# A change to a kernel

A Trainium2 kernel in Tile for eight cores. Each change is traced through the code before it is run; then its result is given, and at the end why.

## The inputs

From the reference program:

~~~python
D_MODEL = 1024
BATCH = 1
SEQ = 512
DEPTH = 1
GRID_W = 64
CTX_LEN = 256
EPS = 1e-6
ROPE_THETA = 10000.0
V_HEAD_DIM = 128
QK_NOPE_DIM = 128
QK_ROPE_DIM = 64
Q_LORA_RANK = 256
KV_LORA_RANK = 256
MLA_HEADS = D_MODEL // (2 * V_HEAD_DIM)
MLA_WIDTH = MLA_HEADS * V_HEAD_DIM
QK_HEAD_DIM = QK_NOPE_DIM + QK_ROPE_DIM
Q_BLOCK = 128
HGRN_KEY_DIM = 128
HGRN_VAL_DIM = 128
HGRN_HEADS = D_MODEL // (2 * HGRN_VAL_DIM)
HGRN_WIDTH = HGRN_HEADS * HGRN_KEY_DIM
CHUNK = 64
MIX_WIDTH = MLA_WIDTH + HGRN_HEADS * HGRN_VAL_DIM
IN_SIZES = (Q_LORA_RANK, KV_LORA_RANK, QK_ROPE_DIM,
            HGRN_WIDTH, HGRN_WIDTH, HGRN_WIDTH, HGRN_WIDTH, HGRN_WIDTH)
IN_COLS = sum(IN_SIZES)
D_FF = -(-8 * D_MODEL // (3 * 256)) * 256
kernel_name = "hymba_mla_hgrn2_dit_block"
_drawn_inputs = setup_float32
def setup_float32(seed: int = 0) -> dict:
    key = jax.random.key(0)
    ks = jax.random.split(key, 24)
    def nrm(k, shape, scale):
        return jax.random.normal(k, shape, jnp.float32) * scale
    def gain(k, shape):
        return 1.0 + nrm(k, shape, 0.05)
    return {
        "x": nrm(ks[0], (BATCH, SEQ, D_MODEL), 1.0),
        "c": nrm(ks[1], (BATCH, D_MODEL), 1.0),
        "ctx": nrm(ks[2], (BATCH, CTX_LEN, D_MODEL), 1.0),
        "c_ctx": nrm(ks[3], (D_MODEL,), 1.0),
        "w_mod": nrm(ks[4], (DEPTH, D_MODEL, 6 * D_MODEL), 0.5 * D_MODEL ** -0.5),
        "b_mod": nrm(ks[5], (DEPTH, 6 * D_MODEL), 0.02),
        "g_norm_mix": gain(ks[6], (DEPTH, D_MODEL)),
        "g_norm_ffn": gain(ks[7], (DEPTH, D_MODEL)),
        "w_in": nrm(ks[8], (DEPTH, D_MODEL, IN_COLS), D_MODEL ** -0.5),
        "g_q_norm": gain(ks[9], (DEPTH, Q_LORA_RANK)),
        "w_uq": nrm(ks[10], (DEPTH, Q_LORA_RANK, MLA_HEADS * QK_HEAD_DIM), Q_LORA_RANK ** -0.5),
        "g_kv_norm": gain(ks[11], (DEPTH, KV_LORA_RANK)),
        "w_ukv": nrm(ks[12], (DEPTH, KV_LORA_RANK, MLA_HEADS * (QK_NOPE_DIM + V_HEAD_DIM)), KV_LORA_RANK ** -0.5),
        "lb_fwd": nrm(ks[13], (DEPTH + 1, HGRN_WIDTH), 0.1),
        "lb_bwd": nrm(ks[14], (DEPTH + 1, HGRN_WIDTH), 0.1),
        "g_hgrn_norm": gain(ks[15], (DEPTH, HGRN_VAL_DIM)),
        "w_out": nrm(ks[16], (DEPTH, MIX_WIDTH, D_MODEL), MIX_WIDTH ** -0.5),
        "w_gate": nrm(ks[17], (DEPTH, D_MODEL, D_FF), D_MODEL ** -0.5),
        "w_up": nrm(ks[18], (DEPTH, D_MODEL, D_FF), D_MODEL ** -0.5),
        "w_down": nrm(ks[19], (DEPTH, D_FF, D_MODEL), D_FF ** -0.5),
        "g_final": gain(ks[20], (D_MODEL,)),
    }
def setup_float32(seed=0):
    import zlib
    import numpy as np
    out = dict(_drawn_inputs(seed))
    spreads = {}
    factors = {'ctx': 5.502,
     'c_ctx': 2.919,
     'g_norm_mix': 3.839,
     'g_norm_ffn': 3.576,
     'g_q_norm': 8.0,
     'w_uq': 3.214,
     'g_kv_norm': 8.0,
     'lb_fwd': 7.306,
     'lb_bwd': 7.534,
     'g_hgrn_norm': 7.772}
    for name, (base, spread) in spreads.items():
        noise = np.random.default_rng([zlib.crc32(name.encode()), seed]).standard_normal(out[name].shape)
        drawn = base * np.exp(spread * noise) if base else spread * noise
        out[name] = __import__('jax').numpy.asarray(drawn.astype(out[name].dtype))
    for name, factor in factors.items():
        out[name] = (out[name] * factor).astype(out[name].dtype)
    return out
def setup_inputs():
    return {k: jnp.asarray(v).astype(jnp.bfloat16) for k, v in setup_float32(0).items()}
~~~

## The kernel

This version passes the check below. Parts that the changes do not touch are left out, as marked.

~~~python
import numpy as np
import concourse.bass as bass
from concourse import mybir
from concourse.masks import make_identity
AF = mybir.ActivationFunctionType
ALU = mybir.AluOpType
AX = mybir.AxisListType
BF = mybir.dt.bfloat16
H16 = mybir.dt.float16
F32 = mybir.dt.float32
G8 = [list(range(8))]
CORES = ("core_a", "core_b", "hbm")
PAIRS = ("core_a", "core_b")
def input_shard_spec():
    return {
        "x": (None, PAIRS, None),
        "ctx": (None, PAIRS, None),
        "c": (None, CORES),
        "c_ctx": (CORES,),
        "w_mod": (None, CORES, None),
        "w_gate": (None, None, CORES),
        "w_up": (None, None, CORES),
        "w_down": (None, CORES, None),
    }
# ... lines 25 to 55 left out
def kernel(tc, ins, outs):
    nc = tc.nc
    E = mybir.EngineType
    with tc.manual_schedule(engines={E.SP, E.PE, E.Activation, E.DVE, E.Pool}):
        _kernel(tc, nc, ins, outs)
def _kernel(tc, nc, ins, outs):
    V, A, P, T, SP = nc.vector, nc.scalar, nc.gpsimd, nc.tensor, nc.sync
    x, ctx = ins["x"][0], ins["ctx"][0]
    w_mod, w_in = ins["w_mod"][0], ins["w_in"][0]
    def after(inst, *deps):
        for dep in deps:
            if dep is not None:
                tc.add_manual_dep(
                    inst.ins, dep.ins.name,
                    mybir.DependencyInfo(mybir.DependencyClass.Sync, mybir.DependencyReason.DATA),
                    reason="load order")
        return inst
    with tc.sbuf_pool(name="sb", bufs=1) as sb, tc.psum_pool(name="ps", bufs=1) as psp:
        TAGS = {"wo": "wh", "fa": "wh", "wga": "wml", "wup": "wm1", "wdn": "msgh", "yr00": "rcvh", "yr01": "rcv",
                "yp00": "wm2", "yp01": "wg", "yp10": "xl", "yr10": "msg", "yr11": "xsq", "fx": "hf"}
        def S(shape, dt, name):
            if name in TAGS.values():
                return sb.tile(shape, dt, name=name, tag=name)
            return sb.tile(shape, dt, name=name, tag=TAGS[name]) if name in TAGS else sb.tile(shape, dt, name=name)
        def P1(name, dt=F32):
            return psp.tile([128, 512 if dt == F32 else 1024], dt, name=name, tag="s", bufs=4)
        def P2(name, tag):
            return psp.tile([128, 1024], F32, name=name, tag=tag)
# ... lines 84 to 94 left out
        V.memset(wsrc[:], 0.0)
        def warm(n):
            junk = P1(f"warm{len(warms)}")
            warms.append(junk)
            for _ in range(n):
                T.matmul(junk[:], wsrc[:, 0:128], wsrc[:], start=True, stop=True)
        warms = []
        WARM1 = 7
        with tc.collective(replica_groups=G8, shared_outs=[t if isinstance(t, bass.AP) else t[:] for t in first], sems=len(first)) as cc:
            sems = iter(cc.sems)
            def gather(out, src, pattern, op="repeat"):
                sem = next(sems)
                inc = cc.remote_dma_broadcast_einops(out, src, remote_sem=sem, **{op: pattern})
                trig = cc.last_trigger
                cc.wait_inc(sem, inc, acquire=[out])
                return trig
# ... lines 111 to 128 left out
            wh = S([128, 4, 8, 256], BF, "wh")
            SP.dma_start(out=wh[:, 0, 0:2], in_=w_in_k[:, 0:2, bass.ds(jj * -1536 + 2112, 256)])
            def load_wh(i):
                return SP.dma_start(out=wh[:, i], in_=w_in_k[:, :, bass.ds(jj * -1536 + (2112 + 256 * i), 256)])
            ident = S([128, 128], BF, "ident")
            make_identity(nc, ident[:])
# ... lines 135 to 162 left out
            V.tensor_tensor(cs[:], cb[:], ce[:], ALU.mult)
            warm(WARM1)
            pm = P1("pm")
            for j in range(16):
                T.matmul(pm[:, 2 * j:2 * j + 2], wm1[:, 128 * j:128 * j + 128], cs[:], start=True, stop=True)
            warm(2)
            psv = P1("psv", BF)
            T.transpose(psv[:, 0:56], sv[0:56, :], ident[0:56, 0:56])
            mown = S([128, 32], F32, "mown")
            mown_done = V.tensor_copy(mown[:], pm[:, 0:32])
            gather(mall[:], mown[:], "R p q -> S p R q")
            tab = S([128, 294], F32, "tab")
            wml = S([128, 8, 576], BF, "wml")
            SP.dma_start(out=wml[:, 0:1, :], in_=w_in_k[:, 0:1, 0:576])
            after(SP.dma_start(out=wh[:, 0, 2:8], in_=w_in_k[:, 2:8, bass.ds(jj * -1536 + 2112, 256)]), mown_done)
            load_wh(1)
            SP.dma_start(out=sv[77:79, :], in_=ins["lb_fwd"][0:2, bass.ds(hd * 128, 128)])
            SP.dma_start(out=sv[79:81, :], in_=ins["lb_bwd"][0:2, bass.ds(hd * 128, 128)])
            load_wh(2)
            SP.dma_start(out=sv[56:64, :], in_=ins["g_norm_ffn"][0].rearrange("(k p) -> k p", p=128))
            SP.dma_start(out=sv[64:72, :], in_=ins["g_final"].rearrange("(k p) -> k p", p=128))
            load_wh(3)
            SP.dma_start(out=sv[72:74, :], in_=ins["g_q_norm"][0].rearrange("(k p) -> k p", p=128))
            SP.dma_start(out=sv[74:76, :], in_=ins["g_kv_norm"][0].rearrange("(k p) -> k p", p=128))
            SP.dma_start(out=wml[:, 1:4, :], in_=w_in_k[:, 1:4, 0:576])
            SP.dma_start(out=sv[76:77, :], in_=ins["g_hgrn_norm"][0:1, :])
            SP.dma_start(out=tab[:], in_=table[bass.ds(pid, 1), :, :].rearrange("o p f -> (o p) f"))
            SP.dma_start(out=wml[:, 4:8, :], in_=w_in_k[:, 4:8, 0:576])
            cosq, sinq = tab[:, 0:64], tab[:, 64:128]
            kcos, mask = tab[:, 128:224], tab[:, 224:288]
            sgn, nsgn, dsel, ndsel, dm1, omd = (tab[:, 288 + i:289 + i] for i in range(6))
            ms1 = S([128, 16, 2], F32, "ms1")
            shm, scm = ms1[:, 0:8, :], ms1[:, 8:16, :]
            am = S([128, 8, 2], F32, "am")
            bT = S([128, 56], F32, "bT")
            def modulation_scalars():
                V.tensor_reduce(ms1[:].rearrange("p j v -> p (j v)"), mall[:].rearrange("p r q -> p q r"), AX.X, ALU.add)
                V.tensor_copy(bT[:], psv[:, 0:56])
                V.tensor_tensor(ms1[:], ms1[:], bT[:, 0:16].unsqueeze(2).to_broadcast([128, 16, 2]), ALU.add)
                V.scalar_tensor_tensor(am[:], scm, 1.0, bT[:, 48:56].unsqueeze(2).to_broadcast([128, 8, 2]),
                                       ALU.add, ALU.mult)
            warm(3)
            xsq = S([128, 1024], BF, "xsq")
            xst = S([128, 2, 3], F32, "xst")
# ... lines 207 to 216 left out
            for v, (n, xs) in enumerate(((128, xl), (64, xc))):
# ... lines 218 to 221 left out
                if v == 1:
                    modulation_scalars()
                    V.tensor_tensor(hf[:, 0:4, 0:128], pxv[0], am[:, 0:4, 0:1].to_broadcast([128, 4, 128]), ALU.mult)
                    warm(2)
                V.tensor_scalar(dg[0:n, v, 0:n], ident[0:n, 0:n], xst[0:n, v, 2:3], None, ALU.mult)
                for k in range(8):
# ... lines 228 to 236 left out
            hm = S([128, 8, 96], H16, "hm")
            A.activation(hm[:, :, 0:64], h[:, :, bass.ds(pp * 64, 64)], AF.Copy)
            A.activation(hm[:, :, 64:96], h[:, :, bass.ds(pp * 32 + 128, 32)], AF.Copy)
            wkp = S([128, 8, 64], BF, "wkp")
            def rope_columns(kk):
                src = wml[:, kk, 512:576]
                for b in range(2):
                    P.tensor_copy(wkp[:, kk].rearrange("p k (a b c) -> p k a b c", a=2, b=2)[:, :, :, b],
                                  src.rearrange("p k (a b c) -> p k a b c", a=2, b=2)[:, :, :, 1 - b])
            gT = S([128, 25], F32, "gT")
            g2T, gfT, ghT = gT[:, 0:8], gT[:, 8:16], gT[:, 20:21]
            lb = S([128, 3], F32, "lb")
            def small_vectors():
                psv2 = P1("psv2", BF)
                T.transpose(psv2[:, 0:81], sv[0:81, :], ident[0:81, 0:81])
                V.tensor_copy(gT[:], psv2[:, 56:81])
                lbt = S([128, 6], F32, "lbt")
                V.tensor_tensor(lbt[:, 0:2], gT[:, 22:25:2], gT[:, 21:24:2], ALU.subtract)
                V.tensor_tensor(lbt[:, 2:3], lbt[:, 1:2], lbt[:, 0:1], ALU.subtract)
                V.scalar_tensor_tensor(lbt[:, 3:4], lbt[:, 2:3], dsel, lbt[:, 0:1], ALU.mult, ALU.add)
                V.tensor_scalar(lbt[:, 3:4], lbt[:, 3:4], 80.0, None, ALU.min)
                A.activation(lbt[:, 4:5], lbt[:, 3:4], AF.Exp)
                V.tensor_scalar(lbt[:, 4:5], lbt[:, 4:5], 1.0, None, ALU.add)
                V.reciprocal(lb[:, 0:1], lbt[:, 4:5])
                V.tensor_scalar(lb[:, 1:2], lb[:, 0:1], -1.0, 1.0, ALU.mult, ALU.add)
                V.tensor_scalar(lb[:, 2:3], lb[:, 0:1], 1.0, -1.0, ALU.mult, ALU.add)
            msgh = S([128, 2, 8, 192], H16, "msgh")
            def evacuate(eng, kind, head, n, src):
                dst = msgh[:, kind].rearrange("p (x h) c -> p x h c", x=2)[:, :, head:head + n, :]
                src = src.unsqueeze(1).to_broadcast([128, 2, n, 192])
                if eng == "A":
                    return A.activation(dst, src, AF.Copy)
                return V.tensor_copy(dst, src)
            def project(ph, c, t0, t1, ks, count, todo):
                for k in ks:
                    for b in range(2):
                        T.matmul(ph[:, 192 * b + t0:192 * b + t1], wh[:, c, k, 128 * b:128 * b + 128],
                                 h[:, k, t0:t1], start=(count == 0), stop=(count == todo - 1))
                        count += 1
# ... lines 276 to 283 left out
                if c == 1:
                    gather(rcvh[:, 0], msgh[:, 0], "R p S c -> S p R c", op="rearrange")
                    rope_columns(slice(0, 4))
            for b in range(2):
                ph = P1(f"ph3{b}")
                for k in range(8):
                    T.matmul(ph[:, 0:192], wh[:, 3, k, 128 * b:128 * b + 128], h[:, k, :],
                             start=(k == 0), stop=(k == 7))
                hg_last = evacuate("VA"[b], 1, 2 + b, 1, ph[:, 0:192].unsqueeze(1))
            hg_send = gather(rcvh[:, 1], msgh[:, 1], "R p S c -> S p R c", op="rearrange")
            rope_columns(slice(4, 8))
            small_vectors()
            wuq = S([128, 2, 768], BF, "wuq")
            after(SP.dma_start(out=wuq[:], in_=ins["w_uq"][0].rearrange("(k p) c -> p k c", p=128)), hg_last)
            wukv = S([128, 2, 1024], BF, "wukv")
            wukv_src = ins["w_ukv"][0].rearrange("(k p) c -> p k c", p=128)
            SP.dma_start(out=wukv[:, :, 0:512], in_=wukv_src[:, :, 0:512])
            SP.dma_start(out=wukv[:, :, 512:1024], in_=wukv_src[:, :, 512:1024])
            wg = S([128, 8, 512], BF, "wg")
            wm2 = S([128, 4096], BF, "wm2")
            for i in range(2):
                SP.dma_start(out=wg[:, 4 * i:4 * i + 4], in_=w_in_k[:, 4 * i:4 * i + 4, 1600:2112])
            xo = S([64, 1024], BF, "xo")
            SP.dma_start(out=xo[:], in_=x[bass.ds(jj * 64, 64), :])
            SP.dma_start(out=wm2[:, 0:2048], in_=w_mod[:, 2048:4096])
            pl = P1("pl")
# ... lines 310 to 329 left out
            fx = S([128, 768], F32, "fx")
            sg = S([128, 768], F32, "sg")
            lgp = S([128, 776], F32, "lgp")
            P.memset(lgp[:, 0:1], 0.0)
            kk_ = S([128, 768], BF, "kk_")
            pieces = (slice(0, 384), slice(384, 768))
            def raw_gates():
                for t0, c0, n, tt in ((0, 0, 128, slice(0, 3)), (384, 0, 128, slice(3, 4)), (512, 128, 64, slice(0, 4))):
                    nt = tt.stop - tt.start
                    V.tensor_scalar(fx[:, t0:t0 + nt * n].rearrange("p (t c) -> p t c", t=nt),
                                    rg[:, bass.ds(dv, 1), tt, c0:c0 + n].rearrange("p o t c -> p (o t) c"), -44.0, None, ALU.max)
            lnf = S([128, 768], F32, "lnf")
            def gates(pc):
                if pc.start:
                    A.activation(fx[:, pc], fx[:, pc], AF.Exp, scale=-1.0)
                A.activation(lgp[:, 1 + pc.start:1 + pc.stop], fx[:, pc], AF.Ln, scale=lb[:, 0:1], bias=1.0)
                A.activation(lnf[:, pc], fx[:, pc], AF.Ln, bias=1.0)
            def keys(pc):
                A.activation(sg[:, pc], lnf[:, pc], AF.Exp, scale=-1.0)
            c31 = fb[:, 11:20]
            c31m = S([128, 9], F32, "c31m")
# ... lines 351 to 360 left out
                def logs():
                    eng.tensor_tensor(lgp[:, o + 1:o + 385], lgp[:, o + 1:o + 385], lnf[:, pc], ALU.subtract)
                def sums():
                    V.tensor_reduce(c31[:, cl], chunks[:, 0:nl, 0:32], AX.X, ALU.add)
                    V.tensor_copy(lg63[:, cl], chunks[:, 0:nl, 63])
                    V.tensor_scalar(c31m[:, cr], c31[:, cr], ndsel, None, ALU.mult)
                def firsts():
                    V.scalar_tensor_tensor(chunks[:, :, 0], c31[:, cr], dm1, chunks[:, :, 0], ALU.mult, ALU.add)
                    V.scalar_tensor_tensor(before[:, :, 0], before[:, :, 0], omd, c31m[:, cr], ALU.mult, ALU.add)
                def scan():
                    V.tensor_tensor_scan(erf[:, pc], rm[:, pc], lgp[:, bass.ds(dv * -1 + (o + 1), 384)], 0.0,
                                         ALU.mult, ALU.add)
# ... lines 373 to 375 left out
            pvt = psp.tile([128, 2048], H16, name="pvt", tag="d1")
# ... lines 377 to 413 left out
            def keys_mla(heads):
                for hh in heads:
                    for kt in range(2):
                        T.matmul(pk[:, 96 * hh:96 * hh + 96], wukv[:, kt, 256 * hh:256 * hh + 128],
                                 l[:, 128 + 96 * kt:224 + 96 * kt], start=(kt == 0), stop=(kt == 1))
# ... lines 419 to 423 left out
            for hh in range(4):
                for kt in range(2):
                    T.matmul(pq[:, 64 * hh:64 * hh + 64], wuq[:, kt, 192 * hh:192 * hh + 128],
                             l[:, 64 * kt:64 * kt + 64], start=(kt == 0), stop=(kt == 1))
            for sw in range(2):
                for hh in range(4):
                    c0 = 256 * sw + 64 * hh
                    for kt in range(2):
                        T.matmul(pqr[0:64, c0:c0 + 64], wqp[:, kt, hh] if sw else wuq[:, kt, 192 * hh + 128:192 * hh + 192],
                                 l[:, 64 * kt:64 * kt + 64], start=(kt == 0), stop=(kt == 1))
            pkv = pk[:, 0:384].rearrange("p (h t) -> p h t", h=4)
# ... lines 435 to 452 left out
            V.tensor_tensor(qt2[:], pqr[0:64, 256:512].rearrange("p (a t) -> p a t", a=4),
                            sinq[0:64].unsqueeze(1).to_broadcast([64, 4, 64]), ALU.mult)
            qv1 = qt1[:].rearrange("p h (f x i) -> p h f x i", f=2, x=2)
            qv2 = qt2[:].rearrange("p h (f x i) -> p h f x i", f=2, x=2)
            for xx in range(2):
                q_last = (V, P)[xx].tensor_tensor(msg[0:64, 4 * xx:4 * xx + 4, 128:160].rearrange("p h (f i) -> p h f i", f=2),
                                         qv1[:, :, :, xx, :], qv2[:, :, :, xx, :], ALU.add)
            qk_send = gather(rcv[:], msg[:], "R p S c -> S p R c", op="rearrange")
            keys(pieces[1])
            identf = S([128, 128], F32, "identf")
            def pool_late():
                P.tensor_scalar(kk_[:, 0:384], sg[:, 0:384], lb[:, 2:3], lb[:, 1:2], ALU.mult, ALU.add)
                P.tensor_copy(vmsg[0:96, 4:8, :], vmsg[0:96, 0:4, :])
                P.tensor_copy(identf[:], ident[:])
                v_send = gather(vr[:], vmsg[:], "R p S c -> S p R c", op="rearrange")
                return v_send
            wo = S([128, 8, 1024], BF, "wo")
            wo_src = ins["w_out"][0].rearrange("(k p) c -> p k c", p=128)
            after(SP.dma_start(out=wm2[:, 2048:4096], in_=w_mod[:, 4096:6144]), q_last)
            for i in (2, 3, 0):
                SP.dma_start(out=wo[:, 2 * i:2 * i + 2, :], in_=wo_src[:, 2 * i:2 * i + 2, :])
            vh = S([128, 8, 128], H16, "vh")
            pg = P1("pg")
            for hh in range(4):
                for k in range(8):
# ... lines 478 to 481 left out
            def scores(qt):
                psS = P2(f"psS{qt}", "d0")
                qn = qsb[:, 0, qt].rearrange("p r i -> p (r i)")
                qp = qsb[:, 1, qt].rearrange("p r i -> p (r i)")
                for b in range(2):
                    T.matmul(psS[:, 512 * b:512 * b + 384], qn, rcv[:, 4 * b:4 * b + 4, 32:128], start=True, stop=False)
                for b in range(2):
                    T.matmul(psS[:, 512 * b:512 * b + 384], qp[0:64, :], rcv[0:64, 4 * b:4 * b + 4, 160:256],
                             start=False, stop=True)
                return psS
            v_send = pool_late()
            sums1()
            firsts1()
            scan1()
            A.activation(vh[0:64, 4:8].rearrange("p j c -> p (j c)"), pvt[0:64, 512:1024], AF.Copy)
            gx = S([128, 256], F32, "gx")
            gc = S([128, 256], F32, "gc")
            A.activation(gc[:], pg[:, 0:256], AF.Relu, bias=c44[:])
            V.tensor_tensor(bct[:], erf[:, 767:768], omd, ALU.mult)
            A.activation(ek[:, 512:768], erf[:, 512:768], AF.Exp, scale=nsgn, bias=bct[:])
            A.activation(ek[:, 384:512], erf[:, 384:512], AF.Exp, scale=nsgn)
            A.activation(eq[:], erf[:, 0:512], AF.Exp, scale=sgn)
            V.tensor_copy(fb[:, 21:29], e63)
            V.tensor_tensor(fb[:, 1:9], e63, lg63[:], ALU.add)
            F = S([128, 8], F32, "F")
            V.tensor_tensor(F[:], fb[:, bass.ds(dv * -10 + 11, 8)], fb[:, bass.ds(dv * -8 + 20, 8)], ALU.add)
            V.tensor_scalar(kk_[:, 384:768], sg[:, 384:768], lb[:, 2:3], lb[:, 1:2], ALU.mult, ALU.add)
            V.tensor_copy(vh[:, 0:4].rearrange("p j c -> p (j c)"), pvt[:, 0:512])
            warm(4)
            V.tensor_tensor(kd[:, 512:768], kk_[:, 512:768], ek[:, 512:768], ALU.mult)
            V.tensor_tensor(kd[:, 0:512], kk_[:, 0:512], ek[:, 0:512], ALU.mult)
            V.tensor_tensor(qd[:].rearrange("p (t c) -> p t c", t=4), rq[:, :, 0:128],
                            eq[:].rearrange("p (t c) -> p t c", t=4), ALU.mult)
            V.tensor_copy(qsb[:, 0], rcv[:, :, 0:32].rearrange("p r (f i) -> p f r i", f=2))
            V.tensor_copy(qsb[:, 1], rcv[:, :, 128:160].rearrange("p r (f i) -> p f r i", f=2))
            V.tensor_tensor(kc[:], kd[:, 0:512], kk_[:, 0:512], ALU.min)
            pktc, pkt = P1("pktc", BF), P1("pkt", BF)
            for c in range(4):
                T.transpose(pktc[0:64, 128 * c:128 * c + 128], kd[:, 512 + 64 * c:576 + 64 * c], ident[:])
# ... lines 521 to 528 left out
            def ds_off(c):
                return (c % 2) * 512 + (c // 2) * 128
            pdc, pdl = P1("pdc"), P2("pdl", "d1")
            for c in range(4):
# ... lines 533 to 549 left out
            def softmax_max(qt, psS):
                sv_ = psS[:].rearrange("p (b c) -> p b c", b=2)[:, :, 0:384]
                mx = S([128, 4], F32, f"mx{qt}")
                V.tensor_reduce(mx[:, 0:1], sv_, AX.XY, ALU.max)
                V.tensor_scalar(mx[:, 1:2], mx[:, 0:1], -scale, None, ALU.mult)
                return mx, S([128, 768], H16, f"pe{qt}")
            def softmax_exp(sm, psS):
                mx, pe = sm
                sv_ = psS[:].rearrange("p (b c) -> p b c", b=2)[:, :, 0:384]
                A.activation(pe[:].rearrange("p (b c) -> p b c", b=2), sv_, AF.Exp, scale=scale, bias=mx[:, 1:2],
                             accum_out=mx[:, 2:3])
            def weights(qt, mx):
                V.reciprocal(mx[:, 3:4], mx[:, 2:3])
                dq = S([128, 128], H16, f"dq{qt}")
                V.tensor_scalar(dq[:], ident[:], mx[:, 3:4], None, ALU.mult)
                return dq
            def probs(qt, pe, dq):
                ppt = [P1(f"ppt{qt}{b}") for b in range(2)]
                for r in range(8):
                    T.matmul(ppt[r // 4][0:96, 128 * (r % 4):128 * (r % 4) + 128], pe[:, 96 * r:96 * r + 96],
                             dq[:], start=True, stop=True)
                return S([96, 8, 128], H16, f"pT{qt}"), ppt
            def out_mla(qt, pT):
                po = P1(f"po{qt}")
                for r in range(8):
                    T.matmul(po[:, 0:128], vr[0:96, r, :], pT[:, r, :], start=(r == 0), stop=(r == 7))
                return po
            def send_mla(qt, po):
                oms = S([128, 8, 16], BF, f"oms{qt}")
                evacuated = A.activation(oms[:].rearrange("p r t -> p (r t)"), po[:, 0:128], AF.Copy)
                return evacuated, gather(omr[qt][:], oms[:], "R p S c -> S p R c", op="rearrange")
            def evac(eng, pT, ppt, b):
                dst, src = pT[:, 4 * b:4 * b + 4, :].rearrange("p r c -> p (r c)"), ppt[b][0:96, :]
                if eng is A:
                    A.activation(dst, src, AF.Copy)
                else:
                    V.tensor_copy(dst, src)
            st = [S([128, 128], F32, f"st{i}") for i in range(8)]
            us, us25 = S([128, 8 * 128], BF, "us"), S([128, 2 * 128], BF, "us25")
            def chain(i):
                V.scalar_tensor_tensor(st[i + 1][:], st[i][:], F[:, bass.ds(dv * (7 - 2 * i) + i, 1)],
                                       pdl[:, bass.ds(dv * (ds_off(7 - i) - ds_off(i)) + ds_off(i), 128)],
                                       ALU.mult, ALU.add)
            def chunk_state(i):
                if i in (2, 5):
                    s = i // 3
                    P.tensor_scalar(us25[:, bass.ds(dp * (128 * (1 - 2 * s)) + 128 * s, 128)], st[i][:],
                                    F[:, bass.ds(dp * (7 - 2 * i) + i, 1)], None, ALU.mult)
                else:
                    A.activation(us[:, bass.ds(da * (128 * (7 - 2 * i)) + 128 * i, 128)], st[i][:], AF.Copy,
                                 scale=F[:, bass.ds(da * (7 - 2 * i) + i, 1)])
            pxr = P1("pxr", BF)
            for k in range(8):
# ... lines 603 to 614 left out
            def max_piece(b, q):
                V.tensor_reduce(mx0[:, 4 + 2 * b + q:5 + 2 * b + q], psS0[:, 512 * b + 192 * q:512 * b + 192 * q + 192],
                                AX.X, ALU.max)
# ... lines 618 to 642 left out
            for c in range(8):
                u = us25[:, 128 * (c // 3):128 * (c // 3) + 128] if c in (2, 5) else us[:, 128 * c:128 * c + 128]
                T.matmul(poh[c % 2][:, 64 * (c // 2):64 * (c // 2) + 64], u,
                         qd[:, 64 * c:64 * c + 64], start=False, stop=(c // 2 == 3))
            warm(1)
            pT0, ppt0 = probs(0, sm0[1], dq0)
            psS1 = scores(1)
            ohs = S([128, 4, 2, 64], BF, "ohs")
            A.activation(ohs[:, :, 0, :], poh[0][:, 0:256].rearrange("p (c t) -> p c t", t=64), AF.Copy)
            ohs_v = V.tensor_copy(ohs[:, :, 1, :], poh[1][:, 0:256].rearrange("p (c t) -> p c t", t=64))
            oh_send = gather(ohr[:], ohs[:].rearrange("p c e t -> p (c e) t"), "R p S c -> S p R c", op="rearrange")
            evac(A, pT0, ppt0, 0)
            evac(V, pT0, ppt0, 1)
            po0 = out_mla(0, pT0)
            warm(1)
            osum = S([128, 4, 64], F32, "osum")
            ohv = ohr[:].rearrange("p (d h) t -> p d h t", d=2)
            V.tensor_tensor(osum[:], ohv[:, 0], ohv[:, 1], ALU.add)
            osf = osum[:].rearrange("p h t -> p (h t)")
            osq = S([128, 256], BF, "osq")
            A.activation(osq[:], osf, AF.Square)
            oms0, om_send0 = send_mla(0, po0)
            sm1 = softmax_max(1, psS1)
            pso = P1("pso")
            T.matmul(pso[:, 0:256], ones[:], osq[:], start=True, stop=True)
            warm(4)
            orr = S([128, 256], F32, "orr")
            A.activation(orr[:], pso[:, 0:256], AF.Ln, scale=1.0 / 128, bias=eps[:])
            A.activation(orr[:], orr[:], AF.Exp, scale=-0.5)
            softmax_exp(sm1, psS1)
            og = S([128, 256], F32, "og")
            V.scalar_tensor_tensor(og[:], osf, ghT, gs[:], ALU.mult, ALU.mult)
            yh = S([128, 4, 64], BF, "yh")
            V.tensor_tensor(yh[:].rearrange("p h t -> p (h t)"), og[:], orr[:], ALU.mult)
            def bcf(v, n=32):
                return v.unsqueeze(2).to_broadcast([128, v.shape[1], n])
            ms2 = S([128, 32], F32, "ms2")
            gt1, sh2, sc2, gt2 = (ms2[:, 8 * i:8 * i + 8] for i in range(4))
# ... lines 681 to 691 left out
            wga = S([128, 8, 352], BF, "wga")
            wga_src = ins["w_gate"][0].rearrange("(k p) c -> p k c", p=128)
            for i in (1,):
                after(SP.dma_start(out=wo[:, 2 * i:2 * i + 2, :], in_=wo_src[:, 2 * i:2 * i + 2, :]), ohs_v)
            SP.dma_start(out=wga[:, 0:4], in_=wga_src[:, 0:4])
            after(SP.dma_start(out=wga[:, 4:8], in_=wga_src[:, 4:8]), oms0)
            wup = S([128, 8, 352], BF, "wup")
            wup_src = ins["w_up"][0].rearrange("(k p) c -> p k c", p=128)
            SP.dma_start(out=wup[:, 0:4], in_=wup_src[:, 0:4])
            SP.dma_start(out=wup[:, 4:8], in_=wup_src[:, 4:8])
            x1, x1_done = [], []
            def mix_hgrn(f):
                pmx = P1(f"pmx{f}")
                for m in range(8):
                    for k in range(4):
                        T.matmul(pmx[:, 32 * m:32 * m + 32], wo[:, 4 + k, 128 * m:128 * m + 128],
                                 yh[:, k, 32 * f:32 * f + 32], start=(m == 0 and k == 0), stop=False)
                return pmx
            def mix_mla(f, pmx):
                ym = omr[f][:].rearrange("p (x h) t -> p h x t", x=2)
                for m in range(8):
                    for k in range(4):
                        T.matmul(pmx[:, 32 * m:32 * m + 32], wo[:, k, 128 * m:128 * m + 128], ym[:, k],
                                 start=False, stop=(m == 7 and k == 3))
                return pmx[:, 0:256].rearrange("p (m t) -> p m t", m=8)
            def mix_send(f, pmx):
                ts = slice(32 * f, 32 * f + 32)
                xa = S([128, 8, 32], F32, f"xa{f}")
                xab = S([128, 8, 32], BF, f"xab{f}")
                V.tensor_tensor(xa[:], pmx, bcf(ga[:]), ALU.mult)
                V.tensor_tensor(xab[:], xa[:], xTa[:, :, ts], ALU.add)
                send = gather(h2a[f][:], xab[:], "R p k t -> S p R k t")
                x1f = S([128, 8, 32], F32, f"x1{f}")
                x1.append(x1f)
                V.tensor_tensor(x1f[:], pmx, bcf(gt1), ALU.mult)
                x1_done.append(V.tensor_tensor(x1f[:], x1f[:], xT[:, :, ts], ALU.add))
                x1q = S([128, 8, 32], BF, f"x1q{f}")
                A.activation(x1q[:], x1f[:], AF.Square)
                return x1q, send
            def norm_half(f, x1q):
                ps1 = P1(f"ps1{f}")
                for m in range(8):
                    T.matmul(ps1[:, 0:32], ones[:], x1q[:, m, :], start=(m == 0), stop=(m == 7))
                r1 = S([128, 32], F32, f"r1{f}")
                A.activation(r1[:], ps1[:, 0:32], AF.Ln, scale=1.0 / 1024, bias=eps[:])
                A.activation(r1[:], r1[:], AF.Exp, scale=-0.5)
                gather(r1a[f][:], r1[:], "R p t -> S p R t")
            acts = [S([128, 3, 256], BF, f"act{f}") for f in range(2)]
            def gate_up(f, i):
                n = 128 if i < 2 else 96
                pgu = P1(f"pgu{f}{i}")
                pga, pup = pgu[0:n, 0:256], pgu[0:n, 256:512]
                for pdst, w in ((pga, wga), (pup, wup)):
                    for k in range(8):
                        T.matmul(pdst, w[:, k, 128 * i:128 * i + n], h2a[f][:, :, k, :], start=(k == 0), stop=(k == 7))
                return pgu
            def scaled(f, i, pgu):
                n = 128 if i < 2 else 96
                pga, pup = pgu[0:n, 0:256], pgu[0:n, 256:512]
                sx = sb.tile([128, 256], F32, name=f"sx{f}{i}", tag="sx", bufs=2)
                gr = sb.tile([128, 256], F32, name=f"gr{f}{i}", tag="gr", bufs=2)
                ur = sb.tile([128, 256], F32, name=f"ur{f}{i}", tag="ur", bufs=2)
                r = r1a[f][0:n].rearrange("p r t -> p (r t)")
                V.tensor_tensor(gr[0:n, :], pga, r, ALU.mult)
                A.activation(sx[0:n, :], gr[0:n, :], AF.Silu, bias=wb[0:n, 2 * i:2 * i + 1])
                V.tensor_tensor(ur[0:n, :], pup, r, ALU.mult)
                def product():
                    V.scalar_tensor_tensor(acts[f][0:n, i, :], ur[0:n, :], wb[0:n, 2 * i + 1:2 * i + 2], sx[0:n, :],
                                           ALU.add, ALU.mult)
                return product
            pmx0 = mix_hgrn(0)
            pT1, ppt1 = probs(1, sm1[1], dq1)
            evac(A, pT1, ppt1, 0)
            evac(V, pT1, ppt1, 1)
            pmx0 = mix_mla(0, pmx0)
            po1 = out_mla(1, pT1)
            oms1, om_send1 = send_mla(1, po1)
            pmx1 = mix_hgrn(1)
            warm(1)
            x1q0, h2_send = mix_send(0, pmx0)
            pb = P1("pb")
            for q, w in enumerate((wga, wup)):
                for i in range(3):
                    n = 128 if i < 2 else 96
                    for k in range(8):
                        c0 = 32 * (2 * i + q)
                        T.matmul(pb[0:n, c0:c0 + 32], w[:, k, 128 * i:128 * i + n], sh2w[:, k, :],
                                 start=(k == 0), stop=(k == 7))
            wb = S([128, 6], F32, "wb")
            pbv = pb[:, 0:192].rearrange("p (j c) -> p j c", c=32)
            V.tensor_copy(wb[:, 0:4], pbv[:, 0:4, 0])
            V.tensor_copy(wb[0:96, 4:6], pbv[0:96, 4:6, 0])
            norm_half(0, x1q0)
            pmx1 = mix_mla(1, pmx1)
            x1q1, h2_send = mix_send(1, pmx1)
            wdn = S([128, 3, 1024], BF, "wdn")
            after(SP.dma_start(out=wdn[:, 0:2, :], in_=ins["w_down"][0, 0:256, :].rearrange("(k p) c -> p k c", p=128)),
                  x1_done[-1])
            SP.dma_start(out=wdn[0:96, 2, :], in_=ins["w_down"][0, 256:352, :])
            pg0 = gate_up(0, 0)
            norm_half(1, x1q1)
            A.preload_act_table_set("silu_and_others")
            product = scaled(0, 0, pg0)
        blocks = [[slice(q, 7 + q, 2) for q in range(2)], [slice(q, q + 3, 2) for q in (0, 1, 4, 5)]]
        yrs = [[S([128, 8, 4, 32], BF, f"yr0{i}") for i in range(2)], [S([128, 8, 2, 32], BF, f"yr1{i}") for i in range(4)]]
        fo = S([64, 1024], BF, "fo")
        fa = S([64, 4, 8, 256], BF, "fa")
        second = [*yrs[0], *yrs[1], fa]
        with tc.collective(replica_groups=G8, shared_outs=[t[:] for t in second], sems=len(second) + 7) as cc2:
            sems2 = iter(cc2.sems)
            def gather(out, src, pattern, op="repeat"):
                sem = next(sems2)
                inc = cc2.remote_dma_broadcast_einops(out, src, remote_sem=sem, **{op: pattern})
                trig = cc2.last_trigger
                cc2.wait_inc(sem, inc, acquire=[out])
                return trig
            ysend = []
            yps = [[S([128, 8, 4, 32], BF, f"yp0{i}") for i in range(2)], [S([128, 8, 2, 32], BF, f"yp1{i}") for i in range(4)]]
            def exchange(f, i):
                ysend.append(gather(yrs[f][i][:], yps[f][i][:], "R p S m t -> S p R m t", op="rearrange"))
            def down(f):
                pd = [P2(f"pd{f}0", "d0")[:, 0:512], P2(f"pd{f}1", "d1")[:, 0:512], P1(f"pd{f}2")[:], P1(f"pd{f}3")[:]]
                def mm(m, i):
                    n = 128 if i < 2 else 96
                    T.matmul(pd[m // 2][:, 256 * (m % 2):256 * (m % 2) + 256], wdn[0:n, i, 128 * m:128 * m + 128],
                             acts[f][0:n, i, :], start=(i == 0), stop=(i == 2))
                def evacuate(m):
                    for q in range(2):
                        mq = m + q
                        dst = yps[0][q][:, :, m // 2, :] if f == 0 else yps[1][m // 4 * 2 + q][:, :, m % 4 // 2, :]
                        src = pd[m // 2][:, 256 * q:256 * q + 256].rearrange("p (r t) -> p r t", r=8)
                        if q == 1:
                            A.activation(dst, src, AF.Copy, scale=gt2[:, mq:mq + 1])
                        else:
                            V.tensor_scalar(dst, src, gt2[:, mq:mq + 1], None, ALU.mult)
                for i in range(2):
                    for m in range(8):
                        T.matmul(pd[m // 2][:, 256 * (m % 2):256 * (m % 2) + 256], wdn[:, i, 128 * m:128 * m + 128],
                                 acts[f][:, i, :], start=(i == 0 and m % 2 == 0), stop=False)
                for m in range(8):
                    T.matmul(pd[m // 2][:, 256 * (m % 2):256 * (m % 2) + 256], wdn[0:96, 2, 128 * m:128 * m + 128],
                             acts[f][0:96, 2, :], start=False, stop=(m % 2 == 1))
                    if m % 2 == 1:
                        evacuate(m - 1)
                    if m % 4 == 3 and f == 1:
                        for q in (0, 1):
                            exchange(1, m // 4 * 2 + q)
                if f == 0:
                    for q in (0, 1):
                        exchange(0, q)
            x2qs = [S([128, 8, 32], BF, f"x2q{f}") for f in range(2)]
            xgs = [S([128, 8, 32], BF, f"xg{f}") for f in range(2)]
            def reduce0():
                x20 = [S([128, 4, 32], F32, f"x20{q}") for q in range(2)]
                x1e, x1o = (x1[0][:, ms] for ms in blocks[0])
                ysum = S([128, 4, 32], F32, "ysum")
                V.tensor_reduce(ysum[:], yrs[0][0][:].rearrange("p r m t -> p m t r"), AX.X, ALU.add)
                half = S([128, 4, 4, 32], F32, "half")
                P.tensor_tensor(half[:], yrs[0][1][:, 0:4], yrs[0][1][:, 4:8], ALU.add)
                P.tensor_tensor(half[:, 0:2], half[:, 0:2], half[:, 2:4], ALU.add)
                P.tensor_tensor(half[:, 0], half[:, 0], half[:, 1], ALU.add)
                P.tensor_tensor(x20[1][:], half[:, 0], x1o, ALU.add)
                P.tensor_tensor(xgs[0][:, blocks[0][1]], x20[1][:], bcf(gfT[:, blocks[0][1]]), ALU.mult)
                def rest():
                    V.tensor_tensor(x20[0][:], ysum[:], x1e, ALU.add)
                    A.activation(x2qs[0][:, blocks[0][0]], x20[0][:], AF.Square)
                    V.tensor_tensor(xgs[0][:, blocks[0][0]], x20[0][:], bcf(gfT[:, blocks[0][0]]), ALU.mult)
                    A.activation(x2qs[0][:, blocks[0][1]], x20[1][:], AF.Square)
                return rest
            def residual1():
                py = [P2(f"py{i}", f"d{i}") for i in range(2)]
                for i in range(4):
                    ms, dst = blocks[1][i], py[i // 2][:, 64 * (i % 2):64 * (i % 2) + 64]
                    T.matmul(dst.rearrange("p (m t) -> p m t", m=2), identf[:], x1[1][:, ms],
                             start=(i % 2 == 0), stop=False)
                return py
            def reduce1(py):
                for i in range(4):
                    dst = py[i // 2][:, 64 * (i % 2):64 * (i % 2) + 64]
                    for r in range(8):
                        T.matmul(dst, ident[:], yrs[1][i][:, r].rearrange("p m t -> p (m t)"),
                                 start=False, stop=(i % 2 == 1 and r == 7))
                    if i % 2 == 1:
                        ms = slice(2 * i - 2, 2 * i + 2)
                        x2 = py[i // 2][:, 0:128].rearrange("p (q m t) -> p m q t", q=2, m=2)
                        A.activation(x2qs[1][:, ms].rearrange("p (m q) t -> p m q t", q=2), x2, AF.Square)
                        V.tensor_tensor(xgs[1][:, ms].rearrange("p (m q) t -> p m q t", q=2), x2,
                                        gfT[:, ms].rearrange("p (m q) -> p m q", q=2).unsqueeze(3).to_broadcast([128, 2, 2, 32]),
                                        ALU.mult)
            def final(f):
                rows = slice(32 * f, 32 * f + 32)
                ps2 = P1(f"ps2{f}")
                pfo = [P1(f"pfo{f}{q}", BF) for q in range(2)]
                def transposes(q):
                    for m in range(4 * q, 4 * q + 4):
                        T.transpose(pfo[q][rows, 128 * (m % 4):128 * (m % 4) + 128], xgs[f][:, m, :], ident[:],
                                    tile_position=(0, 32 * f))
                transposes(0)
                for m in range(8):
                    T.matmul(ps2[rows, 0:1], x2qs[f][:, m, :], ones[:, 0:1], start=(m == 0), stop=(m == 7),
                             tile_position=(0, 32 * f))
                transposes(1)
                r2 = S([64, 1], F32, f"r2{f}")
                A.activation(r2[rows], ps2[rows, 0:1], AF.Ln, scale=1.0 / 1024, bias=eps[rows, :])
                r2_done = A.activation(r2[rows], r2[rows], AF.Exp, scale=-0.5)
                if f == 1:
                    for store in stores:
                        store(r2_done)
                for q in (0, 2, 1, 3):
                    cols = slice(256 * q, 256 * q + 256)
                    src = pfo[q // 2][rows, 256 * (q % 2):256 * (q % 2) + 256]
                    if q < 2:
                        A.activation(fo[rows, cols], src, AF.Copy, scale=r2[rows])
                    else:
                        V.tensor_scalar(fo[rows, cols], src, r2[rows], None, ALU.mult)
                dst = outs[0][0].rearrange("(r f p) c -> f p r c", f=2, p=32)[f]
                for q in (0, 2, 1, 3):
                    cols = slice(256 * q, 256 * q + 256)
                    gather(fa[rows, q], fo[rows, cols], "R p c -> S p R c")
                for q in (0, 2, 1, 3):
                    cols = slice(256 * q, 256 * q + 256)
                    if f == 0 and q % 2 == 1:
                        stores.append(lambda dep, cols=cols, q=q: after(
                            SP.dma_start(out=dst[:, :, cols], in_=fa[rows, q]), dep))
                    else:
                        after(SP.dma_start(out=dst[:, :, cols], in_=fa[rows, q]), ysend[-1])
            stores = []
            for f, i in ((0, 1), (0, 2), (1, 0)):
                last, product = product, scaled(f, i, gate_up(f, i))
                last()
            down(0)
            product()
            product = scaled(1, 1, gate_up(1, 1))
            product()
            pgu = gate_up(1, 2)
            rest = reduce0()
            product = scaled(1, 2, pgu)
            product()
            rest()
            down(1)
            A.preload_act_table_set("natural_log_exp_and_others")
            sums = residual1()
            final(0)
            reduce1(sums)
            final(1)
~~~

## The check

Each version is built for the chip and then run in the instruction-level simulator with its race detector on. The run must end, and the outputs must be finite and agree with the reference within bounds. A version can fail by a data race, a semaphore race, a deadlock, NaN or inf, wrong values, a read of memory that it has not written, or a refusal by the build. The simulator fills memory that was never written with NaN and refuses most reads of bytes that still belong to an earlier tile. Tile gives a tile its slot at its first write; tiles of one tag take their slots in the order in which the code first writes them, while other ready work may be reordered; a deadlock over slots is found when the kernel is built.

## Change 1, to the kernel above

~~~diff
--- before.py
+++ after.py
@@ -186,7 +186,6 @@
             SP.dma_start(out=sv[74:76, :], in_=ins["g_kv_norm"][0].rearrange("(k p) -> k p", p=128))
             SP.dma_start(out=wml[:, 1:4, :], in_=w_in_k[:, 1:4, 0:576])
             SP.dma_start(out=sv[76:77, :], in_=ins["g_hgrn_norm"][0:1, :])
-            SP.dma_start(out=tab[:], in_=table[bass.ds(pid, 1), :, :].rearrange("o p f -> (o p) f"))
             SP.dma_start(out=wml[:, 4:8, :], in_=w_in_k[:, 4:8, 0:576])
             cosq, sinq = tab[:, 0:64], tab[:, 64:128]
             kcos, mask = tab[:, 128:224], tab[:, 224:288]
@@ -293,8 +292,9 @@
             hg_send = gather(rcvh[:, 1], msgh[:, 1], "R p S c -> S p R c", op="rearrange")
             rope_columns(slice(4, 8))
             small_vectors()
+            after(SP.dma_start(out=tab[:], in_=table[bass.ds(pid, 1), :, :].rearrange("o p f -> (o p) f")), hg_last)
             wuq = S([128, 2, 768], BF, "wuq")
-            after(SP.dma_start(out=wuq[:], in_=ins["w_uq"][0].rearrange("(k p) c -> p k c", p=128)), hg_last)
+            SP.dma_start(out=wuq[:], in_=ins["w_uq"][0].rearrange("(k p) c -> p k c", p=128))
             wukv = S([128, 2, 1024], BF, "wukv")
             wukv_src = ins["w_ukv"][0].rearrange("(k p) c -> p k c", p=128)
             SP.dma_start(out=wukv[:, :, 0:512], in_=wukv_src[:, :, 0:512])
@@ -462,6 +462,7 @@
             identf = S([128, 128], F32, "identf")
             def pool_late():
                 P.tensor_scalar(kk_[:, 0:384], sg[:, 0:384], lb[:, 2:3], lb[:, 1:2], ALU.mult, ALU.add)
+                P.tensor_scalar(kk_[:, 384:768], sg[:, 384:768], lb[:, 2:3], lb[:, 1:2], ALU.mult, ALU.add)
                 P.tensor_copy(vmsg[0:96, 4:8, :], vmsg[0:96, 0:4, :])
                 P.tensor_copy(identf[:], ident[:])
                 v_send = gather(vr[:], vmsg[:], "R p S c -> S p R c", op="rearrange")
@@ -505,7 +506,6 @@
             V.tensor_tensor(fb[:, 1:9], e63, lg63[:], ALU.add)
             F = S([128, 8], F32, "F")
             V.tensor_tensor(F[:], fb[:, bass.ds(dv * -10 + 11, 8)], fb[:, bass.ds(dv * -8 + 20, 8)], ALU.add)
-            V.tensor_scalar(kk_[:, 384:768], sg[:, 384:768], lb[:, 2:3], lb[:, 1:2], ALU.mult, ALU.add)
             V.tensor_copy(vh[:, 0:4].rearrange("p j c -> p (j c)"), pvt[:, 0:512])
             warm(4)
             V.tensor_tensor(kd[:, 512:768], kk_[:, 512:768], ek[:, 512:768], ALU.mult)
@@ -654,7 +654,6 @@
             evac(A, pT0, ppt0, 0)
             evac(V, pT0, ppt0, 1)
             po0 = out_mla(0, pT0)
-            warm(1)
             osum = S([128, 4, 64], F32, "osum")
             ohv = ohr[:].rearrange("p (d h) t -> p d h t", d=2)
             V.tensor_tensor(osum[:], ohv[:, 0], ohv[:, 1], ALU.add)
@@ -665,7 +664,7 @@
             sm1 = softmax_max(1, psS1)
             pso = P1("pso")
             T.matmul(pso[:, 0:256], ones[:], osq[:], start=True, stop=True)
-            warm(4)
+            warm(5)
             orr = S([128, 256], F32, "orr")
             A.activation(orr[:], pso[:, 0:256], AF.Ln, scale=1.0 / 128, bias=eps[:])
             A.activation(orr[:], orr[:], AF.Exp, scale=-0.5)
@@ -721,6 +720,8 @@
                 V.tensor_tensor(xa[:], pmx, bcf(ga[:]), ALU.mult)
                 V.tensor_tensor(xab[:], xa[:], xTa[:, :, ts], ALU.add)
                 send = gather(h2a[f][:], xab[:], "R p k t -> S p R k t")
+                return lambda: mix_rest(f, pmx, ts, send)
+            def mix_rest(f, pmx, ts, send):
                 x1f = S([128, 8, 32], F32, f"x1{f}")
                 x1.append(x1f)
                 V.tensor_tensor(x1f[:], pmx, bcf(gt1), ALU.mult)
@@ -760,15 +761,16 @@
                                            ALU.add, ALU.mult)
                 return product
             pmx0 = mix_hgrn(0)
+            pmx0 = mix_mla(0, pmx0)
             pT1, ppt1 = probs(1, sm1[1], dq1)
             evac(A, pT1, ppt1, 0)
+            rest0 = mix_send(0, pmx0)
             evac(V, pT1, ppt1, 1)
-            pmx0 = mix_mla(0, pmx0)
             po1 = out_mla(1, pT1)
             oms1, om_send1 = send_mla(1, po1)
             pmx1 = mix_hgrn(1)
             warm(1)
-            x1q0, h2_send = mix_send(0, pmx0)
+            x1q0, h2_send = rest0()
             pb = P1("pb")
             for q, w in enumerate((wga, wup)):
                 for i in range(3):
@@ -783,7 +785,7 @@
             V.tensor_copy(wb[0:96, 4:6], pbv[0:96, 4:6, 0])
             norm_half(0, x1q0)
             pmx1 = mix_mla(1, pmx1)
-            x1q1, h2_send = mix_send(1, pmx1)
+            x1q1, h2_send = mix_send(1, pmx1)()
             wdn = S([128, 3, 1024], BF, "wdn")
             after(SP.dma_start(out=wdn[:, 0:2, :], in_=ins["w_down"][0, 0:256, :].rearrange("(k p) c -> p k c", p=128)),
                   x1_done[-1])
@@ -926,11 +928,11 @@
             pgu = gate_up(1, 2)
             rest = reduce0()
             product = scaled(1, 2, pgu)
+            A.preload_act_table_set("natural_log_exp_and_others")
             product()
             rest()
             down(1)
-            A.preload_act_table_set("natural_log_exp_and_others")
+            final(0)
             sums = residual1()
-            final(0)
             reduce1(sums)
             final(1)
~~~

### Trace

1. The hunks, in order.
 - Hunk 1 deletes the `SP.dma_start(out=tab[:], ...)` load, which filled SBUF tile `tab` [128, 294] F32.
 - Hunk 2 puts that load back after `small_vectors()`, waiting on `hg_last`. The `wuq` load loses its own wait on `hg_last`.
 - Hunk 3 adds a Pool write of `kk_[:, 384:768]` to `pool_late`.
 - Hunk 4 deletes the Vector write of the same columns.
 - Hunks 5 and 6 delete one `warm(1)` and turn `warm(4)` into `warm(5)`, touching PSUM tag "s".
 - Hunk 7 splits `mix_send` into a sending part and `mix_rest`.
 - Hunk 8 moves `mix_mla(0, pmx0)` before `probs(1, ...)`, and the send of `h2a[0]` between the two `evac` calls.
 - Hunk 9 calls `mix_send(1, pmx1)()`.
 - Hunk 10 moves the activation-table preload ahead of `product()` and `final(0)` ahead of `residual1()`.

2. Hunk 1, question: which bytes does the deleted load own, and who reads them? The views are `cosq, sinq = tab[:, 0:64], tab[:, 64:128]`, `kcos, mask = tab[:, 128:224], tab[:, 224:288]`, and `sgn, nsgn, dsel, ndsel, dm1, omd = (tab[:, 288 + i:289 + i] for i in range(6))`. So `dsel` is i = 2, column 290. `tab` is a name absent from `TAGS`, so it has its own slot and nothing else fills it under another name. The single load covered all 294 columns, and the printed lines hold no other writer.

3. Hunk 2, question: does every reader of those views still come after the new place in the code? The new order is `hg_send = gather(...)`, `rope_columns(slice(4, 8))`, `small_vectors()`, then the `tab` load. The body of `small_vectors` runs at the call, so its instructions are traced there. Its fourth Vector instruction is `V.scalar_tensor_tensor(lbt[:, 3:4], lbt[:, 2:3], dsel, lbt[:, 0:1], ALU.mult, ALU.add)`. Its scalar operand is `dsel`, which is `tab[:, 290:291]`.
 Before the change the load stood in the preamble's SP stream, far ahead of that call. Now the read is traced first and the write second.

4. Could dependency tracking rescue the order? Dependencies come from access history as instructions are traced. At the read, `tab` has no earlier write, so no read-after-write edge exists. When the load is traced afterwards, the recorded relation is write-after-read: the load waits for the read. That forces the wrong order on every schedule. The tile receives its slot only at its first write, so at this read it has neither data nor a slot of its own. Column 290 has therefore not been written when Vector reads it.

5. What does the value feed? `lbt[:, 3:4]` goes through min with 80.0, Exp, the +1.0 and the reciprocal into `lb[:, 0:1]`, and from there into `gates` and `kk_`. If the read were let through, a wrong `lb` would spread from here into every key. The read itself comes first. The other printed uses of the views (`ndsel` and `dm1` in the chunk sums, `sinq` in the query rope, `sgn` and `nsgn` in the Exp calls) are traced after the new load. Readers in the unprinted stretches cannot be listed.

6. Does the `wuq` load need the wait it lost? `wuq` is not in `TAGS`, so its first write overwrites no earlier tile. Its printed readers, the query matmuls, are traced after the load and get ordinary edges. That closes the second part of hunk 2.

7. Hunks 3 and 4, Pool writing `kk_[:, 384:768]`. The operands `kk_`, `sg` and `lb` are all in SBUF, and the Trainium skill (GPSIMD reference) bars this engine only from PSUM. `sg[:, 384:768]` is written by `keys(pieces[1])`, called before `v_send = pool_late()`. The readers (`kd`, and `kc` over 0:512) are traced after it and take cross-engine edges. The columns are written once, because the Vector line is gone. Nothing fails here apart from the inherited `lb`.

8. Hunks 5 and 6, tag "s" with four buffers. Before: `po0`, junk, `pso`, junk. After: `po0`, `pso`, junk with five matmuls. One fewer tile is written, and every junk tile has no reader, so it frees after its own matmuls.

9. Hunks 7 to 9, could the slots lock? First writes run `pmx0`, `ppt10`, `ppt11`, `po1`, `pmx1`, junk, `pb`. The first four fill the four slots. `pmx0` is held until `mix_rest` reads it in `x1f`, as late in the code as the old `mix_send`. `pmx1` needs one slot back: `ppt10` frees after the Scalar `evac`. Even if `pmx1` had to take `pmx0`'s slot, the release is the Vector read in `rest0()`. That read follows Vector work on `ppt11`, which PE wrote before `pmx1`, so no cycle forms.
 `mix_mla(0, ...)` now makes PE wait for `omr[0]` earlier. Its send depends on `po0`, already issued on PE on every core, so no core holds another back.
 The collective semaphores are taken by `next(sems)` in code order. The `h2a[0]` and `omr[1]` gathers exchange positions identically on all eight cores, with the same count.

10. Are the closures sound? `mix_rest` is defined before any call of the lambda, and it returns `x1q, send`, which both callers unpack. `x1` is appended for 0 and then for 1, so `x1_done[-1]` still names half 1.

11. Hunk 10. `final(0)` reads `xgs[0]` and `x2qs[0]`, written in `reduce0` and `rest()` before it. Its PSUM is tag "s", while `residual1` uses "d0" and "d1", freed by the evacuations of `down(1)`. `stores` is filled by `final(0)` and used in `final(1)`, an order that is kept. The preload follows the last Silu, and between it and `final(0)` Scalar runs Square and Copy. The Trainium skill (ScalarE LUTs) puts a load before any activation that needs another set, so the moved preload can cost time only.

12. Weighing. Hunks 3 to 10 show no failure in the printed lines. The read of `dsel` precedes the only write of `tab` in the code, and tracking fixes that order instead of repairing it, so the fault is certain on every schedule. The expected first failure is a read of `tab` before anything has written it. A NaN downstream, or a builder refusal because the tile has no slot yet, would be the same fault surfacing elsewhere.

Verdict before the run: it reads memory that it has not written, or goes out of bounds (chance of passing: 3 in 100).

### Result

The version read memory that it had not written, or went out of bounds.

~~~text
concourse.bass_interp.WorkerFailure: Worker process crashed during simulation: 1 (exit code 1), 2 (exit code 1), 3 (exit code 1), 4 (exit code 1), 5 (exit code 1), 6 (exit code 1), 7 (exit code 1), 8 (exit code 1)
Worker 1 raised RuntimeError: Attempt to read data for sbuf tensor tab_207 (id: 38) accessed memory that's uninitialized
(The other workers' errors are in this exception's `raised`, and on stderr.)
~~~

## Trying a fix

Step 3 names the fault: the message's `tab_207` is `tab`, likely read through `dsel` in `small_vectors()` before its only load is traced. The load must precede that call. Placing it directly before keeps the later load and its wait on `hg_last`.

~~~diff
--- before.py
+++ after.py
@@ -292,6 +292,6 @@
             hg_send = gather(rcvh[:, 1], msgh[:, 1], "R p S c -> S p R c", op="rearrange")
             rope_columns(slice(4, 8))
+            after(SP.dma_start(out=tab[:], in_=table[bass.ds(pid, 1), :, :].rearrange("o p f -> (o p) f")), hg_last)
             small_vectors()
-            after(SP.dma_start(out=tab[:], in_=table[bass.ds(pid, 1), :, :].rearrange("o p f -> (o p) f")), hg_last)
             wuq = S([128, 2, 768], BF, "wuq")
             SP.dma_start(out=wuq[:], in_=ins["w_uq"][0].rearrange("(k p) c -> p k c", p=128))
~~~

The read of `dsel` now follows the load in the code and waits for it. The wait added to the load is for `hg_last`, whose work needs nothing from `small_vectors()`, and the SP loads ahead of it are all traced before that call, so no cycle forms. What remains is a reader of `tab` in a left-out stretch ahead of the load, or a fault in the later hunks that the crash hid. Neither shows in the printed lines, so a pass is likely. Chance of passing: 89 in 100.

The patched version passed the check.

The pass bears out the forecast. Only `small_vectors()` changed sides of the load, and its one read of `tab` is `dsel`, so the cause's "likely" can go. This cures the fault and keeps the hunks of change 1, except that hunk 2's load now stands ahead of `small_vectors()`; no hunk was tested alone, and the patched version was not run on a chip. Vector's stream now waits at `dsel` for a load held behind `hg_last`.

## Why change 1 failed

The simulator refuses most reads of unwritten bytes, this one included, as the message shows. Tile takes a read's producer from the writes traced before it, so a load traced later can only be ordered behind the read. In the kernel before the change, the load stood in the early SP list, ahead of the call, and gave the read a write to wait for.

A chip would be harmed too (not run): Vector would take leftover SBUF bytes as `dsel`, spoiling `lb` and the keys.

The trace in hindsight. The forecast was right, by the right cause. Steps 3 and 4 decided it.

Step 9's "The first four fill the four slots" is not shown rather than false: it holds only if no other "s" tile is still live then, and lines 681 to 691, just ahead, are unprinted. That sentence does not touch the finding. Step 5's list of the other printed uses leaves out `omd`, read in `firsts` and for `bct`; both come after the late load. Step 4's "nor a slot of its own" is not settled by the result: the build went through, and the message speaks of an SBUF tensor whose memory is uninitialized.

Step 5 admitted that unprinted readers could not be listed. The pass settles that none of them stands ahead of the late load on columns that only it fills. The first result settles the doubt left in step 12: the read is refused in the simulator, rather than the build objecting or NaN travelling on. The patched version keeps hunks 3 to 10 of change 1 and passes, so steps 7 to 11 agree with the simulator, though no run tested a hunk alone.

To carry over. When a load is moved down past other code, list every view cut from its tile and look for each of them in that code, the bodies of called helpers included; a small scalar column can be needed far earlier than the tables loaded with it.
